# A change to a kernel

A Trainium2 kernel in raw Bass. Each change is traced through the code before it is run; then its result is given, and at the end why.

## The inputs

From the reference program:

~~~python
D_MODEL = 1024
BATCH = 1
SEQ = 256
DEPTH = 1
CHUNK = 64
EPS = 1e-6
GLA_HEADS = 4
GLA_DK = 128
GLA_DV = 128
GLA_LOWRANK = 16
GLA_TAU = 16.0
GLA_QK = GLA_HEADS * GLA_DK
GLA_V = GLA_HEADS * GLA_DV
SGU_GROUPS = 4
SGU_GROUP_DIM = 128
SGU_BLOCK = 128
SGU_W = SGU_GROUPS * SGU_GROUP_DIM
PEER_HEADS = 8
PEER_DKEY = 256
PEER_NKEYS = 128
PEER_TOPK = 16
PEER_EXPERTS = PEER_NKEYS * PEER_NKEYS
PEER_TOKEN_BLOCK = 128
IN_COLS = (GLA_QK, GLA_QK, GLA_V, GLA_V, GLA_LOWRANK, SGU_W, SGU_W, D_MODEL, D_MODEL)
IN_WIDTH = sum(IN_COLS)
ATTN_HEADS = 8
ATTN_QK_DIM = 32
ATTN_V_DIM = 2 * ATTN_QK_DIM
ATTN_WIDTH = ATTN_HEADS * ATTN_V_DIM
Q_BLOCK = 128
SSM_HEADS = 16
SSM_HEAD_DIM = 64
SSM_WIDTH = SSM_HEADS * SSM_HEAD_DIM
SSM_GROUPS = 2
SSM_HEADS_PER_GROUP = SSM_HEADS // SSM_GROUPS
SSM_STATE = 128
CONV_WIDTH = 4
CHUNK_2 = 128
MIX_WIDTH = ATTN_WIDTH + SSM_WIDTH
D_FF = 2816
Q_COLS = ATTN_HEADS * 2 * ATTN_QK_DIM
K_COLS = ATTN_HEADS * 2 * ATTN_QK_DIM
def setup_inputs(seed=0):
    out = dict(first_inputs(seed))
    for name, value in second_inputs(seed + 1).items():
        if name != "x":
            out[name + "_2"] = value
    return out
def setup_inputs(seed=0):
    import zlib
    import numpy as np
    out = dict(_drawn_inputs(seed))
    spreads = {}
    factors = {'gla_norm_g': 7.925,
     'sgu_ln_g': 11.824,
     'sgu_ln_b': 11.82,
     'sgu_b': 8.311,
     'lambda_q1_2': 8.0,
     'lambda_k1_2': 6.248,
     'lambda_k2_2': 45.925,
     'attn_subln_g_2': 3.068,
     'conv_b_2': 3.429,
     'ffn2_post_g_2': 3.571,
     'norm2_g': 2.829}
    for name, (base, spread) in spreads.items():
        noise = np.random.default_rng([zlib.crc32(name.encode()), seed]).standard_normal(out[name].shape)
        drawn = base * np.exp(spread * noise) if base else spread * noise
        out[name] = __import__('jax').numpy.asarray(drawn.astype(out[name].dtype))
    for name, factor in factors.items():
        out[name] = (out[name] * factor).astype(out[name].dtype)
    return out
~~~

## The kernel

This version passes the check below. Parts that the changes do not touch are left out, as marked.

~~~python
import math
from contextlib import ExitStack
import concourse.bass as bass
from concourse import mybir
P = 128
T, D = 256, 1024
NT, NK = T // P, D // P
RING = 3
PART = 1024
ITEM = 2 * PART
NBUF = 3
EPS = 1e-6
GLA_H, GLA_TAU, CH = 4, 16.0, 64
LOWR = 16
# ... lines 15 to 20 stand in the diff
AT_H, AT_D, AT_V = 8, 32, 64
LAMBDA_INIT = 0.8 - 0.6 * math.exp(0.0)
# ... lines 23 to 29 left out
EXP0 = 2 * len(PANELS1)
FFA0 = EXP0 + P
FFI = 3 * NF // 2
MIX0 = FFA0 + FFI
RAW2 = MIX0 + 2 * 8
# ... lines 35 to 41 stand in the diff
S_FFA = S_EXP + 2 * P
S_MIX = S_FFA + 3 * NF
S_XB, S_ZZ = S_MIX + 12, S_MIX + 24
S_WM = S_MIX + 32
S_FFB = S_WM + 8
S_END = S_FFB + 3 * NF
# ... lines 48 to 56 left out
_parts, _counted = 0, 0
# ... lines 58 to 90 left out
def _wide(name, count, order=range(4)):
# ... lines 92 to 106 left out
assert _parts == S_EXP
for _n in range(EARLY):
# ... lines 109 to 115 stand in the diff
_part(other=("a_used", P - 1)), _part(main="ex3")
_use(*[(f"ex{i}", "dve") for i in range(4)])
# ... lines 118 to 138 left out
assert _parts == S_WM
_wide("wm", 8)
assert _parts == S_FFB
FFB_COUNT = _counted
# ... lines 143 to 149 stand in the diff
           ("xs", 4), ("bm", 1), ("pt", 6), ("att", 2), ("ssm", 4), ("ffb", 4)]
T_AT, _n = {}, 0
# ... lines 152 to 154 left out
STREAMS = {"n1": (0, "norm1"), "ya": (0, "gla"), "yb": (4, None), "mg": (0, None), "n2": (0, "norm2"),
# ... lines 156 to 164 left out
def program(nc, x, panels1, experts, ffa, panels2, ffb, cols, conv_cols, w_low, w_gate_up, w_sgu, k12, w_dt,
            row_ln, row_post, row_small, row_lam, out):
    f32 = mybir.dt.float32
    u32 = mybir.dt.uint32
# ... lines 169 to 174 left out
    with ctx:
        def sb(name, shape, dt=f32):
            return ctx.enter_context(nc.sbuf_tensor(name, shape, dt))
        def sem(name):
            return ctx.enter_context(nc.semaphore(name))
        raw = sb("raw", [P, RING, ITEM])
        whi = sb("whi", [P, NBUF, PART], f32r)
        wlo = sb("wlo", [P, NBUF, PART], f32r)
# ... lines 183 to 188 left out
        i1T, i2T, gT = sel[:, 0], sel[:, 1], sel[:, 2]
        ident = sb("ident", [P, P])
        iota = HAl[:, 0, 0:P]
# ... lines 192 to 195 left out
        ps = ctx.enter_context(nc.psum_tensor("ps", [P, 8, 512], f32))
# ... lines 197 to 201 left out
        class Cut:
            def __init__(self, at=0):
                self.at = at
            def __call__(self, *dims):
                n = math.prod(dims)
                v = arena[:, self.at:self.at + n]
                self.at += n
                assert self.at <= P * T - 64, self.at
                if len(dims) == 2:
                    v = v.rearrange("p (a b) -> p a b", a=dims[0])
# ... lines 212 to 218 stand in the diff
        Kk, V, R, SU, SV = (cut(NT, 512) for _ in range(5))
        GA, GB = cut(NT, D), cut(NT, D)
        L, ZA, O, OSQ = (cut(NT, 512) for _ in range(4))
        ST = cut(4, GLA_H, P)
        QT = cut(4, T)
        LNG, LNB = cut(512), cut(512)
# ... lines 225 to 230 stand in the diff
        WL = cut(NK, LOWR)
        DEC = cut(16)
        BNS, MV = cut(NT, 6), cut(NT, 2)
        assert cut.at <= TAIL_AT
        cut = Cut(TAIL_AT)
        XB1 = cut(NK * T // 2).bitcast(bf16).rearrange("p (k t) -> p k t", k=NK)
        WB1 = cut(NBUF * PART // 2).bitcast(bf16).rearrange("p (b n) -> p b n", b=NBUF)
        IOTA = cut(P)
# ... lines 239 to 256 stand in the diff
        XRAW = cut(XC, T + CONVW - 1)
        XBC = cut(XC, T)
        Z = cut(NT, D)
        AQ, AK = cut(4, T), cut(4, T)
        AV = cut(NT, 512)
        XS_AT = cut.at
        XS, XD = cut(NT, D), cut(NT, D)
# ... lines 264 to 281 left out
        cut = Cut(XS_AT)
        XB2 = cut(NK * T // 2).bitcast(bf16).rearrange("p (k t) -> p k t", k=NK)
        WB2 = cut(NBUF * PART // 2).bitcast(bf16).rearrange("p (b n) -> p b n", b=NBUF)
# ... lines 285 to 287 left out
        TA = [TA0, Cut(at_aout)(SSM_H, P)]
# ... lines 289 to 291 left out
        ASQ = prf[:, 3072:4096].rearrange("p (t n) -> p t n", t=NT)
        SSQ = prf[:, 4096:6144].rearrange("p (t n) -> p t n", t=NT)
# ... lines 294 to 305 stand in the diff
        x_in = [sem(f"x_in{tt}") for tt in range(NT)]
        cols_in, low_in, consts_in, rows_in = sem("cols_in"), sem("low_in"), sem("consts_in"), sem("rows_in")
        final_in, post_in, mix_in, out_done = sem("final_in"), sem("post_in"), sem("mix_in"), sem("out_done")
        pool_const, pool_const2 = sem("pool_const"), sem("pool_const2")
        dve_step, act_step, dve_hidden = sem("dve_step"), sem("act_step"), sem("dve_hidden")
        main_done = sem("main_done")
        main_read = {"act": sem("main_read_act"), "dve": sem("main_read_dve")}
        t_done = sem("t_done")
        t_read = [sem("t_read_0"), sem("t_read_1")]
        norm_sq, norm_ms, norm_sd, norm_out = sem("norm_sq"), sem("norm_ms"), sem("norm_sd"), sem("norm_out")
        x_new, x_half = sem("x_new"), sem("x_half")
        gla_abs, gla_ln, gla_l, gla_e = sem("gla_abs"), sem("gla_ln"), sem("gla_l"), sem("gla_e")
        gla_kd, gla_state = sem("gla_kd"), sem("gla_state")
        head_ms, head_sd = sem("head_ms"), sem("head_sd")
        ya_ready, vn_ready, yb_ready, merged, masked = (sem("ya_ready"), sem("vn_ready"), sem("yb_ready"),
# ... lines 321 to 326 stand in the diff
        small_split = sem("small_split")
        gu_done, silu_done, fa_ready, fa_used = sem("gu_done"), sem("silu_done"), sem("fa_ready"), sem("fa_used")
        dt_abs, dt_ln, ad_ready = sem("dt_abs"), sem("dt_ln"), sem("ad_ready")
        conv_out, conv_silu = sem("conv_out"), sem("conv_silu")
        lam_sum, lam_exp = sem("lam_sum"), sem("lam_exp")
        att_max, att_exp, att_a, att_y = sem("att_max"), sem("att_exp"), sem("att_a"), sem("att_y")
        ta_ready, xd_ready, xskip_ready, xds_ready = (sem("ta_ready"), sem("xd_ready"), sem("xskip_ready"),
                                                      sem("xds_ready"))
        w_ready, ssm_gated, ssm_sq, ssm_y = sem("w_ready"), sem("ssm_gated"), sem("ssm_sq"), sem("ssm_y")
# ... lines 336 to 342 left out
        def read_out(eng, name):
            i = MAIN_AT[name]
            who = MAIN[i][1]
            eng.wait_ge(main_read[who], reads_upto(i, who))
# ... lines 347 to 355 left out
        def t_read_wait(eng, i):
            for stage, pairs in TSTAGES:
                j = i - T_AT[stage]
                if 0 <= j < pairs:
                    if stage in STREAMS:
                        eng.wait_ge(xt_lo, STREAM_AT[stage] + j + 1)
                    else:
                        before = sum(1 for s2, n2 in TSTAGES if s2 not in STREAMS for k in range(n2)
                                     if T_AT[s2] + k <= i and (T_AT[s2] + k) % 2 == i % 2)
                        eng.wait_ge(t_read[i % 2], before)
        def t_read_all(eng, stage, pairs):
            last = T_AT[stage] + pairs - 1
            for i in ((last, last - 1) if pairs > 1 else (last,)):
                t_read_wait(eng, i)
        def t_mine(who, stage, pairs):
            return [j for j in range(pairs) if (T_AT[stage] + j) % 2 == who]
# ... lines 372 to 378 stand in the diff
                eng.wait_ge(main_done, MAIN_AT[n] + 1)
            else:
# ... lines 381 to 403 stand in the diff
        def _(sp):
            for tt in range(NT):
                sp.dma_start(X[:, tt, :], x[0, P * tt:P * tt + P, :]).then_inc(x_in[tt], 16)
            sp.dma_start(C[:, :], cols).then_inc(cols_in, 16)
            sp.dma_start(WL, w_low).then_inc(low_in, 16)
            def wait_item_used(item):
                if item in (RAW2, RAW2 + 1):
                    sp.wait_ge(raw_used, item - RAW2 + 1)
                else:
# ... lines 413 to 438 stand in the diff
                load(MIX0 + j, panels2[j])
            stream(FFB0, FFI, ffb, S_FFB)
            for tt, (done, n) in enumerate(((x_half, 4), (x_new, 6))):
                sp.wait_ge(done, n)
                sp.dma_start(out[0, P * tt:P * tt + P, :], X[:, tt, :]).then_inc(out_done, 16)
            sp.wait_ge(out_done, 16 * NT)
        @block.gpsimd
        def _(pool):
            pool.iota(IOTA, pattern=[[1, P]], base=0, channel_multiplier=0,
                      allow_small_or_imprecise_dtypes=True).then_inc(pool_const, 1)
            pool.memset(ident[:, :], 0.0).then_inc(pool_const, 1)
            pool.memset(MDEC, 1.0).then_inc(pool_const, 1)
            pool.memset(C2, 1.0).then_inc(pool_const, 1)
            pool.memset(ALR[0:32, :], 1.0).then_inc(pool_const, 1)
            pool.wait_ge(pool_const, 5)
            pool.affine_select(out=ident[:, :], in_=ident[:, :], compare_op=ALU.not_equal, fill=1.0, base=0,
                               pattern=[[-1, P]], channel_multiplier=1).then_inc(pool_const, 1)
            pool.affine_select(out=MDEC, in_=MDEC, compare_op=ALU.is_gt, fill=0.0, base=0,
                               pattern=[[-1, P]], channel_multiplier=1).then_inc(pool_const, 1)
            pool.wait_ge(pool_const, 7)
            pool.affine_select(out=MDEC[:, 0:CH], in_=MDEC[:, 0:CH], compare_op=ALU.is_ge, fill=0.0, base=CH - 1,
                               pattern=[[0, CH]], channel_multiplier=-1).then_inc(pool_const, 1)
            pool.affine_select(out=C2[:, 0:1], in_=C2[:, 0:1], compare_op=ALU.is_ge, fill=0.0, base=CH - 1,
                               pattern=[[0, 1]], channel_multiplier=-1).then_inc(pool_const, 1)
            pool.affine_select(out=C2[:, 1:2], in_=C2[:, 1:2], compare_op=ALU.is_ge, fill=0.0, base=-CH,
                               pattern=[[0, 1]], channel_multiplier=1).then_inc(pool_const, 1)
            pool.wait_ge(rows_in, 16 * 3)
# ... lines 466 to 473 stand in the diff
            pool.memset(MGT, 1.0).then_inc(pool_const2, 1)
            pool.memset(XRAW[:, :, 0:CONVW - 1], 0.0).then_inc(pool_const2, 1)
            pool.iota(DB[:, 0:P], pattern=[[1, P]], base=0, channel_multiplier=-1,
                      allow_small_or_imprecise_dtypes=True).then_inc(pool_const2, 1)
            pool.iota(DB[:, P:384], pattern=[[1, T]], base=-P, channel_multiplier=-1,
# ... lines 479 to 488 left out
            pool.wait_ge(part_lo, S_ZZ)
# ... lines 490 to 515 left out
        def _(pe):
# ... lines 517 to 536 left out
            def chunk_in(k):
# ... lines 538 to 542 left out
                        pe.wait_ge(xt_b, B_STREAMS[stage] + (k - STREAMS[stage][0]) // 2 + 1)
# ... lines 544 to 550 stand in the diff
                    last = products(out, (wh[:, k], wl[:, k]), (XTh[:, k], XTl[:, k], x3[:, k]), False,
# ... lines 552 to 559 stand in the diff
                        pe.matmul(out[:, T:], wl[:, k], XTh[:, k], start=False, stop=False)
                    last = pe.matmul(out, wh[:, k], XT[:, k], start=k == 0, stop=k == NK - 1)
                    if k < NK - 1:
                        pe.matmul(out[:, T:], wl[:, k], XTh[:, k], start=False, stop=False)
                return last
            def v_part(outs, p, acts, start, stop, order=range(4)):
                last = []
                for i in order:
# ... lines 568 to 574 stand in the diff
            def wide_panel(names, p, chunks, start=True, order=range(4)):
                for n, k in enumerate(chunks):
                    stop = n == len(chunks) - 1
                    pe.wait_ge(part_lo, p + n + 1)
# ... lines 579 to 586 left out
            def by_token(names, p):
                for name in names:
                    claim(pe, name)
                for j in range(4):
                    pe.wait_ge(part_lo, p + j + 1)
                    for tt in range(NT):
                        t = slice(P * tt, P * tt + P)
                        for q in range(2):
                            k, c = 2 * j + q, slice(512 * q, 512 * q + 512)
# ... lines 596 to 602 stand in the diff
                    if j < 3:
                        last.then_inc(part_used, 1)
            def by_feature(names, p):
                for c in range(2 * len(names)):
                    if c % 2 == 0:
                        claim(pe, names[c // 2])
                    pe.wait_ge(part_lo, p + c + 1)
                    u_part(bank(names[c // 2])[:, T * (c % 2):T * (c % 2) + T], p + c)\
                        .then_inc(main_done if c % 2 else part_used, 1)
            def raw_panel(names, items, acts):
# ... lines 613 to 620 stand in the diff
                                last = pe.matmul(bank(names[2 * tt + hf]), acts[2 * j + k][:, P * tt:P * tt + P],
# ... lines 622 to 625 left out
            pe.wait_ge(pool_const, 6)
            transposes("n1", tiles(XN, NK), norm=0)
# ... lines 628 to 689 left out
            transposes("ya", tiles(O, 4))
# ... lines 691 to 698 left out
            transposes("yb", tiles(SU, 4))
# ... lines 700 to 702 left out
            transposes("mg", tiles(XN, NK), by_half=merged)
# ... lines 704 to 706 left out
            transposes("n2", tiles(XN, NK), norm=1)
# ... lines 708 to 721 left out
            def hidden(p, b):
                u_part(ps[:, 4 + b, 0:T], p).then_inc(h_done, 1)
            def hidden_wide(p, b):
                u_wide(ps[:, 4 + b], p).then_inc(h_done, 1)
            for n in range(UN):
                pe.wait_ge(part_lo, S_EXP + n + 1)
# ... lines 728 to 760 stand in the diff
                pe.wait_ge(h_sum, n + (1 - EARLY))
                hidden_wide(u, b)
                output(n, u + 1, n * 2 + (S_EXP + 4), b)
            def output(n, p, lo, b, start=False, stop=False):
                pe.wait_ge(part_lo, lo)
# ... lines 766 to 921 left out
        def _(act):
            steps = [0]
            parts = [0]
            def split_to(p):
                for q in range(parts[0], p + 1):
                    round_part(act, q)
                parts[0] = max(parts[0], p + 1)
# ... lines 929 to 1021 left out
            for h in range(PEER_H + 1):
# ... lines 1023 to 1026 left out
                if h:
                    b = take(f"sc{h - 1}")
                    read_done(act.activation(SC[:, 2 * h - 2:2 * h].rearrange("p a t k -> p (a t k)"), b, ACT.Copy))
            def early_gelu(n, b):
                act.wait_ge(h_done, n + 1)
                act.activation(G[:, n, :], ps[:, 4 + b, 0:T], ACT.Gelu_apprx_tanh).then_inc(gelu_done, 1)
# ... lines 1033 to 1050 stand in the diff
            act.activation(gT, t_bank("idx", 1)[:, 0:T], ACT.Copy).then_inc(t_read[1], 1)
            t_read_wait(act, T_AT["idx"] + 1)
# ... lines 1053 to 1075 stand in the diff
            split_to(S_PRE + UN - 1)
# ... lines 1077 to 1085 stand in the diff
                expert_gelu(n, n % 2)
# ... lines 1087 to 1097 stand in the diff
            expert_gelu(P - 2, 0)
            split_to(S_EXP + 2 * P - 1)
            expert_gelu(P - 1, 1)
            split_to(S_FFA + 1)
# ... lines 1102 to 1104 left out
            act.dma_start(PG, row_post[1:2, :].broadcast_to([P, D])).then_inc(post_in, 16)
# ... lines 1106 to 1112 left out
            def feed_forward(s0, base):
# ... lines 1114 to 1122 left out
                with act.Fori(1, NF // 2 - 1, 1) as i:
                    for s in range(2):
# ... lines 1125 to 1138 stand in the diff
                split_to(s0 + 3 * NF - 2)
                silu(NF - 2, 0)
# ... lines 1141 to 1150 left out
            act.dma_start(PG, row_post[2:3, :].broadcast_to([P, D])).then_inc(post_in, 16)
# ... lines 1152 to 1224 left out
            act.dma_start(PG, row_post[3:4, :].broadcast_to([P, D])).then_inc(post_in, 16)
# ... lines 1226 to 1230 left out
        def _(dve):
            steps = [0]
# ... lines 1233 to 1239 stand in the diff
                for end in (S_PRE, S_WM, S_END):
                    if p < end:
# ... lines 1242 to 1258 left out
            def norm_mean(i, parts):
                dve.wait_ge(norm_sq, sum(NORM_PARTS[:i + 1]))
                src = nst[:, i % 2, 0:2]
                if parts == 4:
                    s = nst[:, i % 2, 0:4].rearrange("p (t h) -> p t h", t=2)
                    src = nst[:, i % 2, 4:6]
# ... lines 1265 to 1300 left out
            def turned(stage, pairs, dst, gain=None):
                for j in t_mine(0, stage, pairs):
                    turned_pair(stage, j)
                    for q in range(2):
                        k = 2 * j + q
                        src = t_bank(stage, j)[:, T * q:T * q + T]
# ... lines 1307 to 1481 left out
            for side, (rank, dst) in enumerate(((IA, I1S), (IB, I2S))):
                rank = rank.rearrange("p t (h k) -> p (t h) k", h=PEER_H)
                idf = IDF.rearrange("p t (h s) k -> p (t h) s k", s=2)[:, :, side, :]
                for j in range(TOPK):
                    ins = dve.scalar_tensor_tensor(PICK[:, j, :].rearrange("p (n k) -> p n k", k=TOPK), rank, float(j),
                                                   idf[:, :, j:j + 1].broadcast_to(ranks3), ALU.is_equal, ALU.mult)
                link(ins)
# ... lines 1489 to 1505 stand in the diff
            t_read_wait(dve, T_AT["idx"] + 1)
            def gate_times(g, b):
                dve.wait_ge(gate_out, g + 1)
# ... lines 1509 to 1539 stand in the diff
                dve.tensor_copy(HAh[:, b, :], G[:, n, :]).then_inc(dve_hidden, 1)
                dve.wait_ge(dve_hidden, n + 1)
                dve.tensor_tensor(HAl[:, b, :], G[:, n, :], HAh[:, b, :].bitcast(f32), ALU.subtract).then_inc(a_ready, 1)
            for n in range(UN):
                early_hidden(n, n % 2, wait_used=(n >= 2))
                split_to(S_PRE + n + 1)
            with dve.Fori(1, EARLY // UN, 1) as i:
                for s in range(UN):
# ... lines 1548 to 1554 stand in the diff
                dve.wait_ge(h_done, n + 1)
                dve.tensor_reduce(HID[:, b, :], ps[:, 4 + b].rearrange("p (a t) -> p t a", a=2), AX, ALU.add)\
                   .then_inc(h_sum, 1)
            def expert_gate(n, b):
                dve.wait_ge(gelu_done, n + 1)
                dve.wait_ge(a_ready, n)
                dve.tensor_tensor(HAf, HID[:, b, :], G[:, n, :], ALU.mult).then_inc(dve_hidden, 1)
# ... lines 1562 to 1565 left out
                dve.tensor_tensor(HAl[:, b, :], HAf, HAh[:, b, :].bitcast(f32), ALU.subtract).then_inc(a_ready, 1)
            hidden_sum(EARLY, 0)
            for n in range(EARLY, EARLY + UN):
                split_to(S_EXP + 2 + 2 * n)
                hidden_sum(n + 1, (n + 1) % 2)
                expert_gate(n, n % 2)
                split_to(S_EXP + 3 + 2 * n)
            with dve.Fori(1, (P - 2 - EARLY) // UN, 1) as i:
                for s in range(UN):
# ... lines 1575 to 1582 stand in the diff
            parts[0] = S_EXP + 2 * P - 2
            split_to(S_EXP + 2 * P - 2)
            hidden_sum(P - 1, 1)
            expert_gate(P - 2, 0)
            split_to(S_EXP + 2 * P - 1)
# ... lines 1588 to 1604 left out
            def feed_forward(s0, base):
# ... lines 1606 to 1633 left out
                with dve.Fori(1, NF // 2 - 1, 1) as i:
                    for s in range(2):
                        f, p = i * 2 + s, s0 + 2 + 3 * s
# ... lines 1637 to 1644 stand in the diff
                parts[0] = s0 + 3 * NF - 4
# ... lines 1646 to 1804 left out
def kernel(**inputs):
# ... lines 1806 to 1829 left out
    experts = items(np.concatenate([u[:EARLY], v[:EARLY], u[EARLY:EARLY + 2], between, v[-2:]]))
# ... lines 1831 to 1868 left out
~~~

## The check

Each version is built for the chip and then run in the instruction-level simulator with its race detector on. The run must end, and the outputs must be finite and agree with the reference within bounds. A version can fail by a data race, a semaphore race, a deadlock, NaN or inf, wrong values, a read of memory that it has not written, or a refusal by the build. The simulator fills memory that was never written with NaN and refuses most reads of bytes that still belong to an earlier tile. The race detector takes semaphore waits and drains, with what follows from them, as order. Queue order serves between TensorE's matmuls and transposes, except in the row-tile case below; on another engine it does not order a compute instruction's write after an earlier compute instruction's read, whatever the distance. It also counts as data races, when nothing orders them, two engines on one PSUM bank and 32-partition quadrant, reads included; two matmuls from different row tiles of one tiling mode into one bank and quadrant; and two Pool instructions in which different Q7 cores both read or both write the same 16 partitions, the cores being counted from each operand's start partition. A wait on an engine's compute instruction covers its earlier compute instructions. Most reads of SBUF or PSUM bytes last written under another tensor's name are refused, padding included.

## Change 1, to the kernel above

~~~diff
--- before.py
+++ after.py
@@ -15,6 +15,7 @@
 PEER_H, TOPK, NKEYS = 8, 16, 128
 ONES = 8
 BY_ACT = 6
+FOUR = 4
 NEG = -3.0e38
 FF = 2816
 NF = FF // P
@@ -35,7 +36,9 @@
 FFB0 = RAW2 + 2 * 3
 ITEMS = FFB0 + FFI
 S_WA, S_WB, S_WO, S_WQ, S_EXP = (4 * n for n in (10, 11, 12, 14, 18))
-EARLY = 24
+FIRST, BESIDE = 28, 32
+EARLY = FIRST + BESIDE
+S_G = S_EXP + FIRST
 S_PRE = S_EXP + EARLY
 S_LATE = S_EXP + 2 * EARLY
 UN = 2 * NBUF
@@ -109,7 +112,7 @@
     _part(other=("h_done", _n + 1))
 for _n in range(EARLY):
     _part(other=("a_used", _n + 1))
-assert _parts == S_LATE and EARLY % UN == 0 and (P - 2 - EARLY) % UN == 0
+assert _parts == S_LATE and BESIDE % FOUR == 0 and EARLY % UN == 0 and (P - 2 - EARLY) % UN == 0
 _part(other=("h_done", EARLY + 1)), _part(other=("h_done", EARLY + 2))
 for _n in range(EARLY, P - 2):
     _part(other=("h_done", _n + 3)), _part(other=("a_used", _n + 1))
@@ -143,7 +146,19 @@
 _feed_forward(NF, "fb")
 assert _parts == S_END
 MAIN_AT = {name: i for i, (name, _) in enumerate(MAIN)}
-T_PART = {"n1": -1, "ya": S_WA - 1, "yb": S_WA + 3, "mg": S_WO - 1, "n2": S_WQ - 1, "idx": S_PRE - 1,
+I_G, I_PRE = EXP0 + FIRST // 2, EXP0 + EARLY // 2
+def ring_of(n, turn, two, three):
+    if n < two:
+        return n % turn
+    if n < three:
+        return (two + (n - two) % 2) % turn
+    return (two + (n - three)) % turn
+PART_BUF = [ring_of(p, NBUF, S_G, S_PRE) for p in range(S_END)]
+ITEM_SLOT = [ring_of(i, RING, I_G, I_PRE) for i in range(ITEMS)]
+SPARE_BUF, SPARE_SLOT = (S_G + 2) % NBUF, (I_G + 2) % RING
+def before_in(ring, n):
+    return next((m for m in range(n - 1, -1, -1) if ring[m] == ring[n]), None)
+T_PART = {"n1": -1, "ya": S_WA - 1, "yb": S_WA + 3, "mg": S_WO - 1, "n2": S_WQ - 1, "idx": S_G - 2,
           "ffa": S_FFA - 1, "mix": S_MIX - 1, "xs": S_WM - 1, "bm": S_WM - 1, "pt": S_WM - 1, "att": S_WM - 1,
           "ssm": S_WM, "ffb": S_FFB - 1}
 TSTAGES = [("n1", 4), ("ya", 2), ("yb", 2), ("mg", 4), ("n2", 4), ("idx", 2), ("ffa", 4), ("mix", 4),
@@ -212,7 +227,8 @@
                 if len(dims) == 3:
                     v = v.rearrange("p (a b c) -> p a b c", a=dims[0], b=dims[1])
                 return v
-        QP_AT = 24000
+        QP_AT = 2 * D
+        CONST_AT = 28096
         TAIL_AT = 29440
         cut = Cut()
         XN = cut(NT, D)
@@ -225,6 +241,7 @@
         WS = cut(4, P)
         cut = Cut(QP_AT)
         QP = cut(16, T)
+        cut = Cut(CONST_AT)
         MDEC, WG, ALR = cut(P), cut(512), cut(T)
         C2 = cut(2)
         KS = cut(2, P)
@@ -239,18 +256,20 @@
         cut = Cut(EARLY * T)
         SC = cut(16, NT, P)
         CAND = cut(NT, PEER_H, 256)
+        VAL = cut(NT, 16, TOPK)
+        BEST = cut(NT, P)
+        IDX = cut(NT, 16, TOPK).bitcast(u32)
+        CI = cut(NT, P).bitcast(u32)
+        PST = cut(NT, PEER_H)
+        assert cut.at <= CONST_AT
+        cut = Cut(EARLY * T)
         PICK = cut(TOPK * NT * P // 2).bitcast(bf16).rearrange("p (j n) -> p j n", j=TOPK)
-        VAL = cut(NT, 16, TOPK)
         IDF = cut(NT, 16, TOPK)
-        BEST = cut(NT, P)
         GS = cut(NT, P)
         IA, IB = cut(NT, P), cut(NT, P)
         I1S, I2S = cut(NT, P), cut(NT, P)
-        IDX = cut(NT, 16, TOPK).bitcast(u32)
-        CI = cut(NT, P).bitcast(u32)
         CIA = cut(NT, P).bitcast(u32)
-        PST = cut(NT, PEER_H)
-        assert cut.at <= QP_AT
+        assert cut.at <= EARLY * T + 16 * NT * P
         G = arena[:, :].rearrange("p (c t) -> p c t", c=P)
         cut = Cut()
         XN2 = cut(NT, D)
@@ -294,12 +313,8 @@
         MIXA = AQ
         HID, HAf = sel[:, 0:2], sel[:, 2]
         FG = XBC.rearrange("p c t -> p (c t)")[:, 0:D]
-        ones_item = EXP0 + EARLY // 2 + 2
-        ones_slot = ones_item % RING
-        b1 = (S_PRE + 1) % NBUF
-        ONE1 = whi[:, b1:b1 + 2].rearrange("p b (j c) -> p b j c", j=ONES)
-        HOT2 = wlo[:, b1:b1 + 2].rearrange("p b (j c) -> p b j c", j=ONES)
-        ONE2 = raw[:, ones_slot].rearrange("p (b j c) -> p b j c", b=2, j=ONES)
+        ONE1 = [t[:, SPARE_BUF].rearrange("p (j c) -> p j c", j=ONES) for t in (whi, wlo)]
+        ONE2 = raw[:, SPARE_SLOT].rearrange("p (b j c) -> p b j c", b=2, j=ONES)
         slot_ready = [sem(f"slot_ready{s}") for s in range(RING)]
         part_hi, part_lo, part_used = sem("part_hi"), sem("part_lo"), sem("part_used")
         raw_used, xt_hi, xt_lo, xt_b = sem("raw_used"), sem("xt_hi"), sem("xt_lo"), sem("xt_b")
@@ -321,6 +336,7 @@
                                                         sem("merged"), sem("masked"))
         top_shift, top_exp, sel_ready = sem("top_shift"), sem("top_exp"), sem("sel_ready")
         hot_ready, one_ready, one_scaled = sem("hot_ready"), sem("one_ready"), sem("one_scaled")
+        beside_ones, beside_done = sem("beside_ones"), sem("beside_done")
         gate_mm, gate_out, gate_mul = sem("gate_mm"), sem("gate_out"), sem("gate_mul")
         h_sum, gate_sum = sem("h_sum"), sem("gate_sum")
         h_done, gelu_done, a_ready, a_used = sem("h_done"), sem("gelu_done"), sem("a_ready"), sem("a_used")
@@ -372,7 +388,12 @@
         def item_of(p):
             return p // 2 if p < S_WM else p // 2 + 2
         def half(item, h):
-            return raw[:, item % RING, PART * h:PART * h + PART]
+            return raw[:, ITEM_SLOT[item], PART * h:PART * h + PART]
+        def buf(p):
+            return PART_BUF[p]
+        def wait_loaded(eng, item, more=0):
+            nth = ITEM_SLOT[:item + 1].count(ITEM_SLOT[item])
+            eng.wait_ge(slot_ready[ITEM_SLOT[item]], more + 16 * nth)
         def wait_part_used(eng, p):
             kind, n = PART_END[p]
             if kind == "main":
@@ -381,23 +402,23 @@
                 eng.wait_ge({"part_used": part_used, "h_done": h_done, "a_used": a_used, "gu_done": gu_done,
                              "fa_used": fa_used}[kind], n)
         def round_part(act, p):
-            act.wait_ge(slot_ready[item_of(p) % RING], 16 * (item_of(p) // RING + 1))
+            wait_loaded(act, item_of(p))
             if p >= NBUF:
-                wait_part_used(act, p - NBUF)
-            act.activation(whi[:, p % NBUF, :], half(item_of(p), p % 2), ACT.Copy).then_inc(part_hi, 1)
+                wait_part_used(act, before_in(PART_BUF, p))
+            act.activation(whi[:, buf(p), :], half(item_of(p), p % 2), ACT.Copy).then_inc(part_hi, 1)
         def pooled(p):
-            return S_WQ <= p < S_PRE or S_ZZ <= p < S_WM
+            return S_WQ <= p < S_G or S_ZZ <= p < S_WM
         def low_weights(p):
             if pooled(p):
-                return (WB1 if p < S_FFA else WB2)[:, p % NBUF, :]
-            return wlo[:, p % NBUF, :]
+                return (WB1 if p < S_FFA else WB2)[:, buf(p), :]
+            return wlo[:, buf(p), :]
         def third_acts(p):
             if pooled(p):
                 return XB1 if p < S_FFA else XB2
             return XTh
         def rest_part(eng, p):
             eng.wait_ge(part_hi, p + 1)
-            eng.tensor_tensor(low_weights(p), half(item_of(p), p % 2), whi[:, p % NBUF, :].bitcast(f32),
+            eng.tensor_tensor(low_weights(p), half(item_of(p), p % 2), whi[:, buf(p), :].bitcast(f32),
                               ALU.subtract).then_inc(part_lo, 1)
         block = ctx.enter_context(nc.Block())
         @block.sync
@@ -413,26 +434,35 @@
                     p = 2 * (item if item < RAW2 else item - 2) + 1
                     sp.wait_ge(part_lo, p + 1)
             def load(item, src):
-                if item >= RING:
-                    wait_item_used(item - RING)
-                sp.dma_start(raw[:, item % RING, :], src).then_inc(slot_ready[item % RING], 16)
+                before = before_in(ITEM_SLOT, item)
+                if before is not None:
+                    wait_item_used(before)
+                sp.dma_start(raw[:, ITEM_SLOT[item], :], src).then_inc(slot_ready[ITEM_SLOT[item]], 16)
             for j in range(EXP0):
                 load(j, panels1[j])
             def stream(item0, count, src, split0):
                 for j in range(RING):
-                    if item0 + j == ones_item:
+                    if item0 == I_PRE and ITEM_SLOT[item0 + j] == SPARE_SLOT:
                         sp.wait_ge(gate_mm, T // ONES)
                     load(item0 + j, src[j])
                 turns = (count - RING) // RING
                 with sp.Fori(0, turns, 1) as i:
                     for s in range(RING):
                         sp.wait_ge(part_lo, i * (2 * RING) + (split0 + 2 * s + 2))
-                        sp.dma_start(raw[:, (item0 + s) % RING, :], src[i * RING + (RING + s)])\
-                          .then_inc(slot_ready[(item0 + s) % RING], 16)
+                        slot = ITEM_SLOT[item0 + s]
+                        sp.dma_start(raw[:, slot, :], src[i * RING + (RING + s)]).then_inc(slot_ready[slot], 16)
                 for j in range(RING * (turns + 1), count):
                     load(item0 + j, src[j])
-            stream(EXP0, EARLY // 2, experts, S_EXP)
-            stream(EXP0 + EARLY // 2, P - EARLY // 2, experts[EARLY // 2:], S_PRE)
+            stream(EXP0, FIRST // 2, experts, S_EXP)
+            beside = experts[FIRST // 2:]
+            for j in range(2):
+                load(I_G + j, beside[j])
+            with sp.Fori(0, BESIDE // 4 - 1, 1) as i:
+                for s in range(2):
+                    slot = ITEM_SLOT[I_G + s]
+                    sp.wait_ge(part_lo, i * 4 + (S_G + 2 * s + 2))
+                    sp.dma_start(raw[:, slot, :], beside[i * 2 + (2 + s)]).then_inc(slot_ready[slot], 16)
+            stream(I_PRE, P - EARLY // 2, experts[EARLY // 2:], S_PRE)
             sp.dma_start(FG, row_post[0:1, :].broadcast_to([P, D])).then_inc(final_in, 16)
             stream(FFA0, FFI, ffa, S_FFA)
             for j in range(FFB0 - MIX0):
@@ -466,8 +496,10 @@
             for g in range(4):
                 pool.affine_select(out=WS[:, g, 0:CH], in_=WS[:, g, 0:CH], compare_op=ALU.is_ge, fill=0.0,
                                    base=CH - 1, pattern=[[0, CH]], channel_multiplier=-1).then_inc(masked, 1)
+            pool.wait_ge(merged, 4)
+            pool.memset(G[:, FIRST:EARLY, :], 1.0).then_inc(beside_ones, 1)
             pool.wait_ge(part_lo, S_WQ)
-            for p in range(S_WQ, S_PRE):
+            for p in range(S_WQ, S_G):
                 rest_part(pool, p)
             pool.wait_ge(x_new, 2)
             pool.memset(MLE, 1.0).then_inc(pool_const2, 1)
@@ -544,7 +576,7 @@
                 if stage and k + 1 == STREAMS[stage][0] + 2 * dict(TSTAGES)[stage]:
                     chunks_of[0] = None
             def u_part(out, p):
-                wh = whi[:, p % NBUF].rearrange("p (k e) -> p k e", k=NK)
+                wh = whi[:, buf(p)].rearrange("p (k e) -> p k e", k=NK)
                 wl, x3 = low_weights(p).rearrange("p (k e) -> p k e", k=NK), third_acts(p)
                 for k in range(NK):
                     chunk_in(k)
@@ -552,8 +584,8 @@
                                     k == 0, k == NK - 1)
                 return last
             def u_wide(out, p):
-                wh = whi[:, p % NBUF].rearrange("p (k e) -> p k e", k=NK)
-                wl = wlo[:, p % NBUF].rearrange("p (k e) -> p k e", k=NK)
+                wh = whi[:, buf(p)].rearrange("p (k e) -> p k e", k=NK)
+                wl = wlo[:, buf(p)].rearrange("p (k e) -> p k e", k=NK)
                 for k in range(NK):
                     chunk_in(k)
                     if k == NK - 1:
@@ -568,7 +600,7 @@
                     tt, hf = i // 2, i % 2
                     t, c = slice(P * tt, P * tt + P), slice(512 * hf, 512 * hf + 512)
                     last.append(products(outs[i], tuple(a[:, t] for a in acts),
-                                         (whi[:, p % NBUF, c], wlo[:, p % NBUF, c]), True, start, stop))
+                                         (whi[:, buf(p), c], wlo[:, buf(p), c]), True, start, stop))
                 return last
             def hidden_acts(b):
                 return HAh[:, b], HAl[:, b], HAh[:, b]
@@ -596,7 +628,7 @@
                             chunk_in(k)
                             last = products(bank(names[tt]),
                                             (XTh[:, k, t], XTl[:, k, t], third_acts(p + j)[:, k, t]),
-                                            (whi[:, (p + j) % NBUF, c], low_weights(p + j)[:, c]), True,
+                                            (whi[:, buf(p + j), c], low_weights(p + j)[:, c]), True,
                                             k == 0, k == NK - 1)
                         if j == 3:
                             last.then_inc(main_done, 1)
@@ -613,8 +645,8 @@
                 for name in names:
                     claim(pe, name)
                 for j, item in enumerate(items):
-                    pe.wait_ge(slot_ready[item % RING], 16 * (item // RING + 1))
-                    w = raw[:, item % RING, :].rearrange("p (c n) -> p c n", n=512)
+                    wait_loaded(pe, item)
+                    w = raw[:, ITEM_SLOT[item], :].rearrange("p (c n) -> p c n", n=512)
                     for tt in range(NT):
                         for hf in range(2):
                             for k in range(2):
@@ -728,33 +760,47 @@
                 if n >= 2:
                     pe.wait_ge(gelu_done, n - 1)
                 hidden(S_EXP + n, n % 2)
-            with pe.Fori(1, EARLY // UN, 1) as i:
+            with pe.Fori(1, FIRST // UN, 1) as i:
                 for s in range(UN):
                     pe.wait_ge(part_lo, i * UN + (S_EXP + s + 1))
                     pe.wait_ge(gelu_done, i * UN + (s - 1))
                     hidden(S_EXP + s, s % 2)
+            for n in range(FIRST // UN * UN, FIRST):
+                pe.wait_ge(part_lo, S_EXP + n + 1)
+                pe.wait_ge(gelu_done, n - 1)
+                hidden(S_EXP + n, n % 2)
             pe.wait_ge(sel_ready, 1)
             transposes("idx", [s[:, tt, :] for s in (I1S, I2S, GS) for tt in range(NT)])
             def gate_products(b):
                 for j in range(ONES):
                     last = pe.matmul(ps[:, 4 + 2 * b + j // 4, P * (j % 4):P * (j % 4) + P],
-                                     ONE1[:, b, j, :].bitcast(f32), ONE2[:, b, j, :], start=True, stop=True)
+                                     ONE1[b][:, j, :].bitcast(f32), ONE2[:, b, j, :], start=True, stop=True)
                 last.then_inc(gate_mm, 1)
-            pe.wait_ge(gelu_done, EARLY)
-            for g in range(2):
+            def beside(g, s):
+                pe.wait_ge(part_lo, g + (S_G + 1))
+                pe.wait_ge(beside_done, g - 1)
+                u_part(ps[:, s % 2, 0:T], S_G + s).then_inc(h_done, 1)
                 pe.wait_ge(one_ready, g + 1)
                 pe.wait_ge(one_scaled, g + 1)
-                gate_products(g)
-            with pe.Fori(1, T // (2 * ONES), 1) as pair:
-                g = pair * 2
-                for b in range(2):
-                    pe.wait_ge(one_ready, g + (b + 1))
-                    pe.wait_ge(one_scaled, g + (b + 1))
-                    pe.wait_ge(gate_out, g + (b - 1))
-                    pe.wait_ge(gate_mul, g + (b - 1))
-                    gate_products(b)
+                pe.wait_ge(gate_out, g - 1)
+                pe.wait_ge(gate_mul, g - 1)
+                gate_products(s % 2)
+            pe.wait_ge(gelu_done, FIRST)
+            for g in range(FOUR):
+                if g < 2:
+                    pe.wait_ge(part_lo, S_G + g + 1)
+                    u_part(ps[:, g, 0:T], S_G + g).then_inc(h_done, 1)
+                    pe.wait_ge(one_ready, g + 1)
+                    pe.wait_ge(one_scaled, g + 1)
+                    gate_products(g)
+                else:
+                    beside(g, g)
+            with pe.Fori(1, BESIDE // FOUR, 1) as i:
+                for s in range(FOUR):
+                    beside(i * FOUR + s, s)
             pe.wait_ge(gate_out, T // ONES)
             pe.wait_ge(gate_mul, T // ONES)
+            pe.wait_ge(beside_done, BESIDE)
             exps = [bank(f"ex{i}") for i in range(4)]
             def expert(n, u, b):
                 pe.wait_ge(part_lo, n * 2 + (S_EXP + 3))
@@ -1033,18 +1079,18 @@
             for n in range(UN):
                 split_to(S_EXP + n + 2)
                 early_gelu(n, n % 2)
-            with act.Fori(1, EARLY // UN - 1, 1) as i:
+            with act.Fori(1, FIRST // UN - 1, 1) as i:
                 for s in range(UN):
                     n, p = i * UN + s, S_EXP + s + 2
-                    act.wait_ge(slot_ready[item_of(p) % RING], i * 16 + 16 * (item_of(p) // RING + 1))
+                    wait_loaded(act, item_of(p), i * 16)
                     act.wait_ge(h_done, n)
-                    act.activation(whi[:, p % NBUF, :], half(item_of(p), p % 2), ACT.Copy).then_inc(part_hi, 1)
+                    act.activation(whi[:, buf(p), :], half(item_of(p), p % 2), ACT.Copy).then_inc(part_hi, 1)
                     early_gelu(n, s % 2)
-            parts[0] = S_PRE - UN + 2
-            for n in range(EARLY - UN, EARLY):
-                split_to(min(S_EXP + n + 2, S_PRE - 1))
+            turned_to = (FIRST // UN - 1) * UN
+            parts[0] = S_EXP + turned_to + 2
+            for n in range(turned_to, FIRST):
+                split_to(S_EXP + n + 2)
                 early_gelu(n, n % 2)
-            split_to(S_PRE)
             act.wait_ge(top_shift, 1)
             act.activation(GS, GS, ACT.Exp).then_inc(top_exp, 1)
             turned_pair("idx", 1)
@@ -1053,23 +1099,35 @@
             def gate_scale(g, b):
                 act.wait_ge(hot_ready, g + 1)
                 for j in range(BY_ACT):
-                    last = act.activation(ONE2[:, b, j, :], HOT2[:, b, j, :].bitcast(f32), ACT.Copy,
+                    last = act.activation(ONE2[:, b, j, :], ONE2[:, b, j, :], ACT.Copy,
                                           scale=gT[:, bass.ds(g * ONES + j, 1)])
                 last.then_inc(one_scaled, 1)
             def gate_copy(g, b):
                 act.wait_ge(gate_mm, g + 1)
                 src = ps[:, 4 + 2 * b:6 + 2 * b, :].rearrange("p k (j c) -> p c (k j)", j=4)
                 act.activation(G[:, EARLY:, bass.ds(g * ONES, ONES)], src[:, EARLY:], ACT.Copy).then_inc(gate_out, 1)
-            act.wait_ge(part_lo, S_PRE)
+            def beside_gelu(g, b):
+                act.wait_ge(h_done, g + (FIRST + 1))
+                act.activation(ps[:, b, 0:T], ps[:, b, 0:T], ACT.Gelu_apprx_tanh).then_inc(gelu_done, 1)
             gate_scale(0, 0)
-            gate_scale(1, 1)
-            gate_copy(0, 0)
-            with act.Fori(1, T // (2 * ONES), 1) as pair:
-                g = pair * 2
-                for b in range(2):
-                    gate_scale(g + b, b)
-                    gate_copy(g + (b - 1), 1 - b)
-            gate_copy(T // ONES - 1, 1)
+            split_to(S_G + 1)
+            for g in range(1, FOUR):
+                beside_gelu(g - 1, (g - 1) % 2)
+                split_to(S_G + g + 1)
+                gate_copy(g - 1, (g - 1) % 2)
+                gate_scale(g, g % 2)
+            with act.Fori(1, BESIDE // FOUR, 1) as i:
+                for s in range(FOUR):
+                    g, p = i * FOUR + s, S_G + s + 1
+                    beside_gelu(g - 1, (s - 1) % 2)
+                    wait_loaded(act, item_of(p), i * 32)
+                    act.wait_ge(h_done, g + FIRST)
+                    act.activation(whi[:, buf(p), :], half(item_of(p), p % 2), ACT.Copy).then_inc(part_hi, 1)
+                    gate_copy(g - 1, (s - 1) % 2)
+                    gate_scale(g, s % 2)
+            parts[0] = S_PRE + 1
+            beside_gelu(BESIDE - 1, 1)
+            gate_copy(BESIDE - 1, 1)
             def expert_gelu(n, b):
                 act.wait_ge(h_sum, n + (1 - EARLY))
                 act.activation(HID[:, b, :], HID[:, b, :], ACT.Gelu_apprx_tanh).then_inc(gelu_done, 1)
@@ -1077,9 +1135,9 @@
             with act.Fori(1, EARLY // UN, 1) as i:
                 for s in range(UN):
                     n, p = i * UN + s, S_PRE + s
-                    act.wait_ge(slot_ready[item_of(p) % RING], i * 16 + 16 * (item_of(p) // RING + 1))
+                    wait_loaded(act, item_of(p), i * 16)
                     act.wait_ge(a_used, n - 2)
-                    act.activation(whi[:, p % NBUF, :], half(item_of(p), p % 2), ACT.Copy).then_inc(part_hi, 1)
+                    act.activation(whi[:, buf(p), :], half(item_of(p), p % 2), ACT.Copy).then_inc(part_hi, 1)
             parts[0] = S_LATE
             for n in range(EARLY, EARLY + UN):
                 split_to(S_EXP + 3 + 2 * n)
@@ -1087,11 +1145,11 @@
             with act.Fori(1, (P - 2 - EARLY) // UN, 1) as i:
                 for s in range(UN):
                     n, p = i * UN + (EARLY + s), S_LATE + 2 + 2 * s
-                    act.wait_ge(slot_ready[item_of(p) % RING], i * (2 * 16) + 16 * (item_of(p) // RING + 1))
+                    wait_loaded(act, item_of(p), i * (2 * 16))
                     act.wait_ge(a_used, n - 1)
-                    act.activation(whi[:, p % NBUF, :], half(item_of(p), 0), ACT.Copy).then_inc(part_hi, 1)
+                    act.activation(whi[:, buf(p), :], half(item_of(p), 0), ACT.Copy).then_inc(part_hi, 1)
                     act.wait_ge(h_done, n + 2)
-                    act.activation(whi[:, (p + 1) % NBUF, :], half(item_of(p), 1), ACT.Copy).then_inc(part_hi, 1)
+                    act.activation(whi[:, buf(p + 1), :], half(item_of(p), 1), ACT.Copy).then_inc(part_hi, 1)
                     expert_gelu(n, s % 2)
             parts[0] = S_EXP + 2 * P - 2
             split_to(S_EXP + 2 * P - 2)
@@ -1125,14 +1183,14 @@
                         f, p = i * 2 + s, s0 + 2 + 3 * s
                         for j in range(3):
                             q = p + j
-                            act.wait_ge(slot_ready[item_of(q) % RING], i * 16 + 16 * (item_of(q) // RING + 1))
+                            wait_loaded(act, item_of(q), i * 16)
                             if j == 0:
                                 act.wait_ge(part_used, f + (counted + 1))
                             elif j == 1:
                                 act.wait_ge(gu_done, f + (base + 1))
                             else:
                                 act.wait_ge(fa_used, f + used)
-                            act.activation(whi[:, q % NBUF, :], half(item_of(q), q % 2), ACT.Copy)\
+                            act.activation(whi[:, buf(q), :], half(item_of(q), q % 2), ACT.Copy)\
                                .then_inc(part_hi, 1)
                         silu(f, s)
                 parts[0] = s0 + 3 * NF - 4
@@ -1233,7 +1291,7 @@
             parts = [0]
             def split_to(p):
                 for q in range(parts[0], p + 1):
-                    if not (S_WQ <= q < S_PRE or S_ZZ <= q < S_WM):
+                    if not pooled(q):
                         rest_part(dve, q)
                 parts[0] = max(parts[0], p + 1)
             def limit(p):
@@ -1489,17 +1547,17 @@
                 for n in (8, 4, 2):
                     link(dve.tensor_tensor(PICK[:, 0:n, :], PICK[:, 0:n, :], PICK[:, n:2 * n, :], ALU.add))
                 link(dve.tensor_tensor(dst.rearrange("p t k -> p (t k)"), PICK[:, 0, :], PICK[:, 1, :], ALU.add))
+            dve.wait_ge(pool_const, 1)
+            dve.tensor_copy(iota, IOTA)
+            dve.wait_ge(part_lo, S_G)
+            split_to(S_G)
             dve.wait_ge(top_exp, 1)
             pst = PST.rearrange("p t h -> p (t h)")
             link(dve.tensor_reduce(pst, gs, AX, ALU.add))
             link(dve.reciprocal(pst, pst))
             dve.tensor_tensor(gs, gs, pst.unsqueeze(2).broadcast_to([P, NT * PEER_H, TOPK]), ALU.mult)\
                .then_inc(sel_ready, 1)
-            dve.wait_ge(gelu_done, EARLY)
-            split_to(S_PRE)
             turned_pair("idx", 0)
-            dve.wait_ge(pool_const, 1)
-            dve.tensor_copy(iota, IOTA)
             dve.tensor_copy(i1T, t_bank("idx", 0)[:, 0:T])
             link(dve.tensor_copy(i2T, t_bank("idx", 0)[:, T:2 * T]))
             dve.sem_inc(t_read[0], 1)
@@ -1509,31 +1567,51 @@
                 src = ps[:, 4 + 2 * b:6 + 2 * b, :].rearrange("p k (j c) -> p c (k j)", j=4)[:, 0:EARLY]
                 early = G[:, 0:EARLY, bass.ds(g * ONES, ONES)]
                 dve.tensor_tensor(early, early, src, ALU.mult).then_inc(gate_mul, 1)
+            def beside_times(g, b, m):
+                dve.wait_ge(gelu_done, g + (FIRST + 1))
+                dve.wait_ge(gate_mul, g + 1)
+                slot = G[:, FIRST + m, :] if isinstance(m, int) else G[:, bass.ds(m + FIRST, 1), :].squeeze(1)
+                dve.tensor_tensor(slot, slot, ps[:, b, 0:T], ALU.mult).then_inc(beside_done, 1)
+            def hots(out, idx, g, n):
+                shape = [P, n, P]
+                return dve.tensor_tensor(out, iota.bitcast(f32).unsqueeze(1).broadcast_to(shape),
+                                         idx[:, bass.ds(g * ONES, n)].unsqueeze(2).broadcast_to(shape),
+                                         ALU.is_equal)
             def one_hots(g, b, first=False):
-                def hots(out, idx, n):
-                    shape = [P, n, P]
-                    return dve.tensor_tensor(out, iota.bitcast(f32).unsqueeze(1).broadcast_to(shape),
-                                             idx[:, bass.ds(g * ONES, n)].unsqueeze(2).broadcast_to(shape),
-                                             ALU.is_equal)
-                hots(HOT2[:, b, 0:BY_ACT, :], i2T, BY_ACT).then_inc(hot_ready, 1)
-                hots(ONE1[:, b], i1T, ONES)
+                hots(ONE2[:, b, 0:BY_ACT, :], i2T, g, BY_ACT).then_inc(hot_ready, 1)
+                hots(ONE1[b], i1T, g, ONES)
                 if not first:
-                    gate_times(g + (-2), b)
+                    dve.wait_ge(beside_done, g - 1)
+                    gate_times(g - 1, 1 - b)
                 for j in range(BY_ACT, ONES):
                     t1 = bass.ds(g * ONES + j, 1)
                     ins = dve.tensor_scalar(ONE2[:, b, j, :], iota.bitcast(f32), i2T[:, t1], gT[:, t1], ALU.is_equal,
                                             ALU.mult)
                 ins.then_inc(one_ready, 1)
-            for g in range(2):
-                one_hots(g, g, first=True)
-            with dve.Fori(1, T // (2 * ONES), 1) as pair:
-                g = pair * 2
-                for b in range(2):
-                    dve.wait_ge(gate_mm, g + (b - 1))
-                    one_hots(g + b, b)
-            for b in range(2):
-                gate_times(T // ONES - 2 + b, b)
+            dve.wait_ge(beside_ones, 1)
+            for g in range(FOUR):
+                split_to(S_G + g)
+                if g >= 2:
+                    dve.wait_ge(gate_mm, g - 1)
+                one_hots(g, g % 2, first=g == 0)
+                if g:
+                    beside_times(g - 1, (g - 1) % 2, g - 1)
+            with dve.Fori(1, BESIDE // FOUR, 1) as i:
+                for s in range(FOUR):
+                    g, p = i * FOUR + s, S_G + s
+                    dve.wait_ge(part_hi, g + (S_G + 1))
+                    dve.tensor_tensor(wlo[:, buf(p), :], half(item_of(p), p % 2), whi[:, buf(p), :].bitcast(f32),
+                                      ALU.subtract).then_inc(part_lo, 1)
+                    dve.wait_ge(gate_mm, g - 1)
+                    one_hots(g, s % 2)
+                    beside_times(g - 1, (s - 1) % 2, g - 1)
+            parts[0] = S_PRE
+            split_to(S_PRE)
+            dve.wait_ge(beside_done, BESIDE - 1)
+            gate_times(BESIDE - 1, 1)
+            beside_times(BESIDE - 1, 1, BESIDE - 1)
             dve.wait_ge(gate_mul, T // ONES)
+            dve.wait_ge(beside_done, BESIDE)
             def early_hidden(n, b, wait_used=True):
                 if wait_used:
                     dve.wait_ge(a_used, n - 1)
@@ -1548,7 +1626,7 @@
                     n, p = i * UN + s, S_PRE + s + 1
                     early_hidden(n, s % 2)
                     dve.wait_ge(part_hi, n + (S_PRE + 2))
-                    dve.tensor_tensor(wlo[:, p % NBUF, :], half(item_of(p), p % 2), whi[:, p % NBUF, :].bitcast(f32),
+                    dve.tensor_tensor(wlo[:, buf(p), :], half(item_of(p), p % 2), whi[:, buf(p), :].bitcast(f32),
                                       ALU.subtract).then_inc(part_lo, 1)
             parts[0] = S_LATE + 1
             def hidden_sum(n, b):
@@ -1575,8 +1653,8 @@
                     n, p = i * UN + (EARLY + s), S_LATE + 2 + 2 * s
                     for j in range(2):
                         dve.wait_ge(part_hi, n * 2 + (S_EXP + 3 + j))
-                        dve.tensor_tensor(wlo[:, (p + j) % NBUF, :], half(item_of(p), j),
-                                          whi[:, (p + j) % NBUF, :].bitcast(f32), ALU.subtract).then_inc(part_lo, 1)
+                        dve.tensor_tensor(wlo[:, buf(p + j), :], half(item_of(p), j),
+                                          whi[:, buf(p + j), :].bitcast(f32), ALU.subtract).then_inc(part_lo, 1)
                         if j == 0:
                             hidden_sum(n + 1, (s + 1) % 2)
                             expert_gate(n, s % 2)
@@ -1637,8 +1715,8 @@
                         for j in range(3):
                             q = p + j
                             dve.wait_ge(part_hi, f * 3 + (s0 + 3 + j))
-                            dve.tensor_tensor(wlo[:, q % NBUF, :], half(item_of(q), q % 2),
-                                              whi[:, q % NBUF, :].bitcast(f32), ALU.subtract).then_inc(part_lo, 1)
+                            dve.tensor_tensor(wlo[:, buf(q), :], half(item_of(q), q % 2),
+                                              whi[:, buf(q), :].bitcast(f32), ALU.subtract).then_inc(part_lo, 1)
                             if j == 0:
                                 gate_add(f, s)
                         times_up(f, s)
~~~

### Trace

1. Hunks in order.
 - Constants: FOUR=4, FIRST=28, BESIDE=32, EARLY=60. With S_EXP=72: S_G=100, S_PRE=132, S_LATE=192. EXP0=36, I_G=50, I_PRE=66.
 - `ring_of`, `PART_BUF`, `ITEM_SLOT`: buffers and raw slots follow a table. `T_PART["idx"]` becomes S_G-2.
 - Arena: QP at 2048, constants still at 28096, and PICK, IDF, GS and others laid over SC.
 - ONE1 is whi and wlo buffer 0; ONE2 is the spare raw slot; HOT2 is gone.
 - Semaphores beside_ones and beside_done are added; `wait_loaded` replaces the slot_ready formula.
 - SP: a two-slot loop for 16 items. Pool: memset of G[:, 28:60] to 1, pooled parts end at S_G.
 - PE: 28 early hiddens, then 32 "beside" steps with u_part in banks 0/1 and gates in banks 4 to 7.
 - - ACT: early loop bounded by FIRST, in-place scaling of ONE2, `beside_gelu` in place in PSUM, a loop with `wait_loaded(act, item_of(p), i * 32)`.
 - DVE: iota copied earlier, `beside_times`, a loop splitting parts beside the gates. The rest renames `% NBUF` to `buf`.

2. Rings by hand. Parts below 100 use p%3, so 97, 98, 99 are in 1, 2, 0. Parts 100 to 131 alternate 1, 2. From 132: 1, 2, 0. SPARE_BUF=102%3=0. Items below 50 use i%3, so 47, 48, 49 are in 2, 0, 1. Items 50 to 65 alternate 2, 0. From 66: 2, 0, 1. SPARE_SLOT=52%3=1. Spare buffer and slot are untouched through the beside phase, as ONE1 and ONE2 need.

3. Arena bounds. SC 15360 to 19456, CAND to 23552, VAL 24064, BEST 24320, IDX 24832, CI 25088, PST 25104, under 28096. The overlay: PICK 17408, IDF 17920, GS 18176, IA/IB 18688, I1S/I2S 19200, CIA 19456, equal to its asserted limit. Whether every SC read is waited for before the overlay's first write lies in lines left out.

4. Does the memset of G[:, 28:60] hit live data? It covers 7168 to 15360: GA, GB, L, ZA, O, OSQ. `pool.wait_ge(merged, 4)` precedes it. The increments of merged are not printed, so this one stays with the left-out lines. SC begins at 15360, past the memset. QP at 2048 to 6144 is later overwritten by early_gelu, but ACT has taken every sc bank by then, so the score matmuls that read QP have finished.

5. SP, first phase: 14 items. Three loop trips load indices 3 to 11, then 12 and 13. Next `load(I_G + j, ...)`: item 50 into slot 2 after item 47 (part_lo 96), item 51 into slot 0 after item 48 (part_lo 98). The loop has 32//4-1=7 trips of two items, 14, total 16. Trip i, s loads item 52+2i+s once `part_lo >= 4i + 102 + 2s`. At i=0: items 52 and 53 after part_lo 102 and 104. At i=1, s=0: item 54 after part_lo 106. The last, item 65 at i=6, s=1, needs 128. These are exactly the last parts of the item being replaced.

6. ACT before the gates. Loop trips i=1, 2 cover n=6 to 17; six parts are three items, one per slot, so `i * 16` is right. Then parts[0]=92 and n=18 to 27 call split_to up to 101. Part 100 waits for part 97: h_done 26; part 101 for part 98: h_done 27. PE's hiddens 25 and 26 need part_lo 98 and 99 and gelu_done 24 and 25. No cycle there.

7. Is buffer 0 free when DVE writes ONE1[0]? DVE waits top_exp, which ACT issues after early_gelu(27), behind h_done 28. Part 99's weights have been read. `dve.wait_ge(part_lo, S_G)` orders the writing of raw slot 1 after Pool's read of item 49, and the part_lo increments from Pool before those from DVE.

8. Beside prologue, g=0 to 3. PE g=0 needs part_lo 101, which DVE's split_to(S_G) supplies; one_ready 1 and one_scaled 1 follow, gate_mm becomes 1. DVE g=1 splits part 101, writes hots, waits gate_out 1 in gate_times(0). ACT g=1: h_done 29, gelu in bank 0, then part 102 (item 51, slot 0), gate_copy(0), gate_scale(1). hot_ready 2 precedes DVE's wait, so this moves. PE g=2 asks part_lo 103, beside_done 1, gate_out 1, gate_mul 1. ACT g=2 rounds part 103, g=3 rounds part 104, which is the first half of item 52: `wait_part_used` of 102 gives h_done 31. The bare split_to uses `more=0` and the table count, so it asks for exactly item 52.

9. PSUM and G ordering. beside_times(m) waits gelu_done m+29 and gate_mul m+1; gate_times(g-1) waits beside_done g-1 and its own gate_out. The two read-modify-writes of G are chained. PE reuses a low bank at beside_done g-1, which covers step g-2. In the gate banks, DVE reads only after gate_out, so ACT and DVE do not meet there. ACT's in-place gelu writes 4-byte words of PSUM, which the Trainium skill's PSUM page allows.

10. ACT loop, first trip i=1, s=0: g=4, `p = S_G + s + 1` = 101, the real part is 105, in item 52, slot 2. What count does `wait_loaded(act, item_of(p), i * 32)` ask? item_of(101)=50. Loads in slot 2 through item 50: items 2, 5, ..., 47 are 16, plus item 50, makes 17. The wait is 16*17+32=304. Item 52 is load 18 of that slot, completing at 288. So 304 means item 54's load.

11. Could item 54 already be on its way? Step 5: SP issues it at part_lo 106. part_lo 106 is DVE's split of part 105, in its loop at s=1: `dve.wait_ge(part_hi, g + (S_G + 1))` with g=5 is 106. part_hi 106 is the increment of the very activation ACT has not reached; after the prologue part_hi is 105. Nothing else raises slot_ready of slot 2. The cycle is ACT on SP, SP on DVE, DVE on ACT.

12. Is 32 perhaps the true stride? One trip is four parts, hence two items, one in slot 2 and one in slot 0: each slot gains one DMA, 16, per trip. The late expert loop with `i * (2 * 16)` covers twelve parts, six items, two per slot, so there 32 fits. Here it does not. ACT cannot pass this wait, and PE and DVE then run dry.

13. Remaining places, briefly. SP's last expert stream: item 68 into slot 1 waits gate_mm 32; 98 items with 31 trips and two extra add up. PE's final waits on beside_done 32 match 32 beside_times.

14. Weighing. Steps 10 and 11 give a closed cycle on every schedule, at the first trip of ACT's beside loop. The SC overlay and the memset after merged rest on left-out lines and are only possibilities. The forecast is a hang in which ACT waits for slot_ready 304 in slot 2 while it stands at 288.

Verdict before the run: it deadlocks (chance of passing: 3 in 100).

### Result

The version deadlocked.

~~~text
DeadlockException: Deadlock detected!
simulate(): machine quiescent with 12 timeline(s) still parked — deadlock:
  Core 0: ACT waits for SP, SP waits for PL, PL waits for DVE, DVE waits for ACT.
  The program has branches, so an instruction said to be still to come may never run.
  Core 0: ACT is stuck at I-5827 (EventSemaphore, just before kernel.py:1125): slot_ready2 (Sem102) is 288 and must be >= 304. SP I-200 (DMACopy, kernel.py:464) adds 16 on each pass of its loop, and SP is stuck in that loop at I-9175; 14 more instructions would add to it.
  Core 0: SP is stuck at I-9175 (FusedRegOps, just before kernel.py:464): part_lo (Sem104) is 105 and must be >= 106. PL I-546 (TensorTensor, kernel.py:421) would add 1, but comes 12 instructions after I-530, where PL is stuck; 119 more instructions would add to it.
  Core 0: PL is stuck 
~~~

## Trying a fix

Step 12 found this fault: the stride `i * 32`. The message ties to it directly: ACT needs `slot_ready2` at 304 while it is 288, SP needs `part_lo` 106 and finds 105. The text breaks off at PL. The other `wait_loaded` strides match their loops.

~~~diff
--- before.py
+++ after.py
@@ -1121,5 +1121,5 @@
                     g, p = i * FOUR + s, S_G + s + 1
                     beside_gelu(g - 1, (s - 1) % 2)
-                    wait_loaded(act, item_of(p), i * 32)
+                    wait_loaded(act, item_of(p), i * 16)
                     act.wait_ge(h_done, g + FIRST)
                     act.activation(whi[:, buf(p), :], half(item_of(p), p % 2), ACT.Copy).then_inc(part_hi, 1)
~~~

Part 105 now waits for 288, which item 52 supplies; item 54 gives 304 for part 108, and part 132 at the last trip asks for load 25 of slot 2, which is item 66. Buffers, halves and the handshakes of gates and hiddens recount correctly. The remaining risk is what the hang hid: a fault in the code behind this wait. A pass is likelier than not. Chance of passing: 77 in 100.

The patched version passed the check.

The pass confirms that `i * 16` ends the hang and that no fault hidden behind it shows in the simulator; the patched version was not run on a chip. The patch cures the fault: part 105 asks for 288, which item 52 supplies. It adds no order beyond what the copies need and gives up no overlap and no part of the change. The forecast's doubt about the overlay and the memset rested on left-out lines.

## Why change 1 failed

The deciding rule comes from the code: the amount that a wait grows per trip must equal what its semaphore gains per trip. Before the change the gate loop rounded no parts. ACT's early loop covered six parts, three items, one load in each of three slots, and its `i * 16` fitted. A chip would hang too, since the waits themselves cannot be met, and the Trainium skill's page on debugging hangs names unsatisfiable semaphore waits as a cause; not run there.

The trace in hindsight. The forecast of the trace was right. Steps 10 and 11 decided it and hold, and step 12 named the stride that fits. Step 11's cycle leaves out PL, which the message puts in, likely because later Pool instructions add to the same semaphore; by the code the next increment is DVE's, so the shorter form stands. Step 3 (the overlay on SC) and step 4 (the memset after `merged`) rested on left-out lines. The patched version keeps both, so the check found no fault in either.

To carry over. When a loop over a ring is written, or rewritten with another number of slots or parts per trip, count the loads each slot gains in one trip, multiply by 16, and compare the first trip's wait value with the last load that can be issued before it.
